# A change to a kernel

A Trainium2 kernel in raw Bass. Each change is traced through the code before it is run; then its result is given, and at the end why.

## The inputs

From the reference program:

~~~python
D_MODEL = 1024
BATCH = 1
SEQ = 512
DEPTH = 1
GRID_W = 64
CTX_LEN = 256
N_MIXERS = 2
N_A_LAYERS = (DEPTH + N_MIXERS - 1) // N_MIXERS
N_B_LAYERS = DEPTH // N_MIXERS
POOL_WINDOWS = (2, 4, 8, 16)
POOL_GROUPS = 4
POOL_GROUP_DIM = D_MODEL // POOL_GROUPS
NA_HEADS = 16
NA_HEAD_DIM = D_MODEL // NA_HEADS
WIN_H = 8
WIN_W = 16
COL_BAND = 2 * WIN_W
D_FF = 2816
CONV_W = 3
ADA_CHUNKS = 6
EPS = 1e-6
NEG_INF = -1e30
DEPTH_2 = 2
CHUNK = 64
Q_BLOCK = 128
N_HEADS = 16
HEAD_DIM = 64
D_ATT = N_HEADS * HEAD_DIM
SSM_GROUP = 16
D_SSM = D_MODEL
N_GROUPS = D_SSM // SSM_GROUP
STATE = 64
_FF_RAW = -(-8 * D_MODEL // 3)
D_FF_2 = -(-_FF_RAW // 256) * 256
N_FOX = (DEPTH_2 + 1) // 2
N_S5 = DEPTH_2 // 2
DT_MIN = 1e-3
DT_MAX = 1e-1
_drawn_inputs = setup_inputs
def setup_inputs(seed=0):
    out = dict(first_inputs(seed))
    for name, value in second_inputs(seed + 1).items():
        if name != "x":
            out[name + "_2"] = value
    return out
def setup_inputs(seed=0):
    import zlib
    import numpy as np
    out = dict(_drawn_inputs(seed))
    spreads = {}
    factors = {'ffn_conv_b': 3.846,
     'fox_q_gain_2': 4.061,
     'fox_k_gain_2': 4.102,
     's5_lam_re_2': 200.0,
     'mix_post_gain_2': 2.757,
     'ffn_post_gain_2': 3.717,
     's5_log_dt_2': 37.28,
     's5_lam_im_2': 34.456,
     's5_b_re_2': 48.048,
     's5_b_im_2': 48.224,
     's5_c_re_2': 48.864,
     's5_c_im_2': 48.12}
    for name, (base, spread) in spreads.items():
        noise = np.random.default_rng([zlib.crc32(name.encode()), seed]).standard_normal(out[name].shape)
        drawn = base * np.exp(spread * noise) if base else spread * noise
        out[name] = jnp.asarray(drawn.astype(out[name].dtype))
    for name, factor in factors.items():
        out[name] = (out[name] * factor).astype(out[name].dtype)
    return out
~~~

## The kernel

This version passes the check below. Parts that the changes do not touch are left out, as marked.

~~~python
from contextlib import ExitStack
import numpy as np
import concourse.bass as bass
from concourse import mybir
P = 128
F32 = mybir.dt.float32
F32R = mybir.dt.float32r
BF16 = mybir.dt.bfloat16
ALU = mybir.AluOpType
ACT = mybir.ActivationFunctionType
D = 1024
T = 512
TB = T // P
KT = D // P
# ... lines 15 to 46 left out
LEAD = 3
# ... lines 48 to 92 left out
def build(nc, dram, out):
    with ExitStack() as ctx:
# ... lines 95 to 108 left out
        hh = at("hh", [KT, T], F32R, h_at)
        hl = at("hl", [KT, T], F32R, h_at + 4 * KT * T)
# ... lines 111 to 254 left out
        bank = [ctx.enter_context(nc.psum_tensor(f"bank{i}", [P, T], F32)) for i in range(8)]
# ... lines 256 to 267 left out
        lo_done = sem("lo_done")
        slot_mm = sem("slot_mm")
# ... lines 270 to 341 left out
        sqh_done = sem("sqh_done")
        qf_done = sem("qf_done")
# ... lines 344 to 440 left out
        def _(sp):
            def ring_free(n):
                if n >= RING:
                    sp.wait_ge(slot_mm, n - RING + 1)
# ... lines 445 to 530 left out
            def down_loads(first, dn, t0=None):
                for idx in range(DNS):
                    load_down(first, idx, dn)
                    if t0 is not None:
# ... lines 535 to 591 left out
            sp.wait_ge(slot_mm, S_S5I - TAIL)
# ... lines 593 to 650 left out
        def _(act):
            own = Tally(act, act_own)
            def hi(n):
                if n >= SLOTS:
                    return
                act.wait_ge(raw_full[n % RING], RAW_LANDED[n])
                if n < S_UP1:
                    act.wait_ge(pool_ws, n + 1)
                act.activation(w_hi[:, n % RING, :], raw[:, n % RING, :], ACT.Copy).then_inc(hi_done, 1)
# ... lines 660 to 666 left out
            def squares_a(q, n_last):
                act.wait_ge(slot_mm, n_last + 1)
# ... lines 669 to 673 left out
            def evict_h(q, b):
                for h in range(2):
                    act.wait_ge(t_mm, 8 * q + 2 * b + h + 1)
                    src = bank_a(q, 2 * (b % 2) + h)[:, :]
                    act.activation(h_view(hh, q, b, h), t_view(src, q), ACT.Copy).then_inc(hh_done, 1)
            def boundary(q, first):
                for b in range(TB):
                    if b == TB - 1 and q != LAST:
                        hi(first + 1)
# ... lines 683 to 695 left out
                    if q == 0 and b == 2:
                        hi(first)
# ... lines 698 to 712 left out
                hi(first + 2)
# ... lines 714 to 719 left out
            def conv_up(first, f, base):
                for j in range(HT):
# ... lines 722 to 726 left out
                    for s in range(2):
                        hi(n + s + LEAD)
                        act.wait_ge(slot_mm, n + s + 1)
# ... lines 730 to 735 left out
            def silu_up(first, f, base):
                for j in range(HT):
                    n = first + 2 * j
                    hi(n + LEAD)
                    act.wait_ge(slot_mm, n + 1)
# ... lines 741 to 743 left out
                    hi(n + 1 + LEAD)
# ... lines 745 to 757 left out
            def down(q, first, t0=None):
                for idx in range(DNS):
                    hi(first + idx + LEAD)
# ... lines 761 to 764 left out
                    act.wait_ge(slot_mm, first + idx + 1)
                    if idx == HALF_DN - 1:
                        squares_a(q, first + idx)
                    if t0 is not None:
# ... lines 769 to 771 left out
                hi(first + DNS)
# ... lines 773 to 784 left out
            def startup():
# ... lines 786 to 793 left out
                           .then_inc(xt_done, 1)
                act.wait_ge(vec_mm, 1)
                act.activation(vec_t[0:ADA_B, :], bank[0][0:ADA_B, 0:P], ACT.Copy).then_inc(vec_done, 1)
                act.wait_ge(xt_done, 2 * TB)
                for b in range(TB):
                    own.add(act.activation(junk_x[:, :], xt[:, b, :], ACT.Square, scale=1 / 32,
                                           accum_out=ss_x[:, b:b + 1]))
                    own.settle()
                act.activation(std2[:, :], ss_x[:, :], ACT.Sqrt, bias=eps[:, 0:1]).then_inc(std_x, 1)
                act.wait_ge(r_x, 1)
                act.wait_ge(xf_mm, 2 * TB)
                for b in range(TB):
                    act.activation(u[:, b, :], xt[:, b, :], ACT.Copy, scale=rn2[:, b:b + 1]).then_inc(xr_done, 1)
                act.wait_ge(band_done, 1)
                act.activation(band_hi[:, :, :, :], band_f[:, :, :, :], ACT.Copy).then_inc(bandh_done, 1)
                bc_copy(0, gpost, 2)
                bc_copy(1, gpre, 4)
                for n in range(2):
                    hi(S_POOL + n)
                act.wait_ge(bc_mm, 2)
                for b in range(TB):
                    act.wait_ge(u_done, b + 1)
                    act.activation(u_hi[:, b, :], u[:, b, :], ACT.Copy).then_inc(uh_done, 1)
                act.wait_ge(bandl_done, 1)
                for k in range(KT):
                    act.wait_ge(win_mm, k + 1)
                    act.activation(hh[:, k, :], bank[k][:, :], ACT.Copy).then_inc(vh_done, 1)
                bc_copy(2, gpost, 0)
                squares_a(0, S_POOL)
                bc_copy(3, gpre, 4)
                bc_copy(4, gsh, 6)
                boundary(0, S_UP1)
            def attend_exp(jj):
                for part, heads in enumerate((WIDE, REST)):
                    act.wait_ge(mx_done, 2 * jj + part + 1)
                    for h, qb in heads:
                        r = row_at(h, qb)
                        act.activation(prob[:, h, P_AT[qb]:P_AT[qb] + P * (qb + 1)], s_at(h, qb), ACT.Exp,
                                       bias=nmax[:, r], accum_out=rsum[:, r]).then_inc(exp_done, 1)
            def attend_pt(jj):
                if jj:
                    act.wait_ge(pv_mm, jj)
                for t, (src, dst) in enumerate(t_parts(pt_hi)):
                    act.wait_ge(pt_mm, 5 * jj + t + 1)
                    act.activation(dst, src, ACT.Copy).then_inc(pth_done, 1)
            def head_scale(nxt, t):
                act.wait_ge(hs_mm, 2 * nxt + t + 1)
                act.activation(hr[:, t, :], HS_BANK[t][:, :], ACT.Ln, bias=eps[:, 0:1]).then_inc(ln_done, 1)
                act.wait_ge(ln_done, 2 * nxt + t + 1)
                act.activation(hr[:, t, :], hr[:, t, :], ACT.Exp, scale=-0.5).then_inc(hr_done, 1)
            def values_out(f, n):
                act.wait_ge(slot_mm, n + 1)
                for b in range(TB):
                    src = (bank_b(1, b) if f == 0 else bank_a(1, b))[:, :].rearrange("p (j c) -> p j c", j=4)
                    act.activation(vo_hi[:, 4 * f + 1:4 * f + 5, P * b:P * b + P], src, ACT.Copy).then_inc(vv_hi, 1)
            def fox():
                for idx in range(KT):
                    hi(S_V + idx + LEAD)
                    if idx == 4:
                        act.wait_ge(wf_in, 16 * 8)
                        act.activation(wf_hi[:, :, :], wf_raw[:, :, :], ACT.Copy).then_inc(wf_split, 1)
                    if idx == 5:
                        values_out(0, S_V + 3)
                values_out(1, S_V + KT - 1)
                act.preload_act_table_set("natural_log_exp_and_others")
                act.wait_ge(z_ready, 1)
                lz = cums[0:CR, :]
                own.add(act.activation(lz, f_z[0:CR, :], ACT.Abs))
                own.settle()
                own.add(act.activation(lz, lz, ACT.Exp, scale=-1.0))
                own.settle()
                act.activation(lz, lz, ACT.Ln, bias=1.0).then_inc(f_act, 1)
                for i in range(-1, KT):
                    n = S_QKG + 3 * (i + 1)
                    nxt = i + 1 if i + 1 < KT else None
                    if i >= 0:
                        attend_exp(i)
                    hi(n + LEAD)
                    if nxt is not None:
                        act.wait_ge(slot_mm, n + 1)
# ... lines 874 to 889 stand in the diff
                        act.activation(gsig[:, nxt % 2, :], bank[0][:, :], ACT.Sigmoid).then_inc(g_done, 1)
                        act.preload_act_table_set("natural_log_exp_and_others")
                prime(ACT.Sqrt)
                for idx in range(5, KT):
                    hi(S_FO + idx)
                squares_a(2, S_FO + 3)
                hi(S_UP2)
                boundary(2, S_UP2)
            def evict_u(i):
                act.wait_ge(slot_mm, S_S5I + i + 1)
                act.activation(us[:, i, :], bank[4 + i % 2][:, :], ACT.Copy).then_inc(ut_done, 1)
                act.wait_ge(ut_done, i + 1)
                act.dma_start(u_dram[i], us[:, i, :]).then_inc(u_out, 16)
            def u_read(i):
                act.wait_ge(u_out, 16 * (i + 1))
                if i >= 2:
                    act.wait_ge(st_mm, i - 1)
                act.dma_start(ub[:, i, :].rearrange("p (g j) -> p g j", g=8),
                              u_dram[i].rearrange("(g c) (s j) -> (c s) g j", c=CH, s=BLK)).then_inc(ub_in[i % 2], 16)
            def gelu(i):
                act.wait_ge(out_mm, i + 1)
                act.wait_ge(u_out, 16 * (i + 1))
                act.activation(ye[:, i, :], bank[i % 4][:, :], ACT.Gelu_apprx_tanh).then_inc(ye_done, 1)
            def high_y(i):
                act.wait_ge(y_in[i % 4], 16 * BLK * (i // 4 + 1))
                act.activation(hh[:, i, :], yfm[:, i, :], ACT.Copy).then_inc(yh_done, 1)
            def gate(m):
                act.wait_ge(slot_mm, S_GLU + m + 1)
                if m >= 2:
                    act.wait_ge(z_done, m - 1)
                act.activation(by_block(sg[:, m % 2, :]), by_place(glu_bank(m)[:, :]), ACT.Sigmoid).then_inc(sig_done, 1)
            def s5():
                hi(S_S5I + LEAD)
                for i in range(6):
                    evict_u(i)
                    hi(S_S5I + i + 1 + LEAD)
                    u_read(i)
                gelu(0)
                gelu(1)
                y_write(act, 1)
                y_read(act, 1)
                evict_u(6)
                hi(S_GLU + 2)
                u_read(6)
                evict_u(7)
                u_read(7)
                high_y(0)
                high_y(1)
                hi(S_GLU + 3)
                gelu(2)
                gelu(3)
                y_write(act, 3)
                hi(S_GLU + 4)
                y_read(act, 3)
                high_y(2)
                high_y(3)
                gelu(4)
                gelu(5)
                y_write(act, 5)
                y_read(act, 5)
                gelu(6)
                gelu(7)
                y_write(act, 7)
                high_y(4)
                high_y(5)
                y_read(act, 7)
                high_y(6)
                high_y(7)
                prime(ACT.Sigmoid)
                for m in range(KT):
                    gate(m)
                    hi(S_GLU + m + 5)
                prime(ACT.Sqrt)
                for idx in range(5, KT):
                    hi(S_S5O + idx)
                squares_a(4, S_S5O + 3)
                hi(S_UP3)
                boundary(4, S_UP3)
            startup()
            conv_up(S_UP1, 0, BANK_B[0])
# ... lines 970 to 977 left out
        def _(dve):
            own = Tally(dve, dve_own)
            def lo(n):
# ... lines 981 to 983 left out
                dve.tensor_tensor(w_lo[:, n % RING, :], raw[:, n % RING, :], w_hi[:, n % RING, :].bitcast(F32),
                                  ALU.subtract).then_inc(lo_done, 1)
# ... lines 986 to 988 left out
            def ts(out_, a, s1, s2, op0, op1=None):
                own.add(dve.tensor_scalar(out_, a, s1, s2, op0) if op1 is None else
# ... lines 991 to 1001 left out
            def low_h(q, b):
                for h in range(2):
                    dve.wait_ge(hh_done, 8 * q + 2 * b + h + 1)
                    src = bank_a(q, 2 * (b % 2) + h)[:, :]
                    dve.tensor_tensor(h_view(hl, q, b, h), t_view(src, q), h_view(hh, q, b, h).bitcast(F32),
# ... lines 1007 to 1086 left out
            def conv_up(first, f, base):
                for j in range(HT):
                    n = first + 2 * j
                    for s in range(2):
                        lo(n + s + LEAD)
# ... lines 1092 to 1109 left out
            def silu_up(first, f, base):
                for j in range(HT):
                    n = first + 2 * j
                    lo(n + LEAD)
                    dve.wait_ge(act_done, HT * f + j + 1)
                    dve.wait_ge(slot_mm, n + 2)
# ... lines 1116 to 1120 left out
                    lo(n + 1 + LEAD)
# ... lines 1122 to 1136 left out
            def start_tables(t0):
                dve.wait_ge(slot_mm, S_DN1 if t0 == 0 else S_DN2)
# ... lines 1139 to 1179 left out
            def down(q, first, t0=None):
                if t0 is not None:
                    start_tables(t0)
                for idx in range(DNS):
                    lo(first + idx + LEAD)
                    if t0 is not None:
# ... lines 1186 to 1216 left out
                for part, heads in enumerate((WIDE, REST)):
                    dve.wait_ge(exp_done, 2 * QB * jj + (2 if part == 0 else 2 * QB))
                    r = slice(0, 2) if part == 0 else slice(2, 8)
                    own.add(dve.reciprocal(rinv[:, r], rsum[:, r]))
                    own.settle()
                    for h, qb in heads:
                        pr = prob[:, h, P_AT[qb]:P_AT[qb] + P * (qb + 1)]
                        dve.tensor_scalar(pr, pr, rinv[:, row_at(h, qb)], None, ALU.mult).then_inc(p_done, 1)
            def pt_split(jj):
                for t, ((src, hi_), (_, lo_)) in enumerate(zip(t_parts(pt_hi), t_parts(pt_lo))):
                    dve.wait_ge(pth_done, 5 * jj + t + 1)
                    dve.tensor_tensor(lo_, src, hi_.bitcast(F32), ALU.subtract).then_inc(pt_done, 1)
            def copy_qk(nxt, t, n):
                dve.wait_ge(sqh_done, 2 * nxt + t + 1)
                dve.tensor_copy(qf[:, t, :], bank[t][:, :]).then_inc(qf_done, 1)
            def make_qk(nxt, t):
                dve.wait_ge(qf_done, 2 * nxt + t + 1)
                dve.wait_ge(hr_done, 2 * nxt + t + 1)
                own.add(dve.scalar_tensor_tensor(qf[:, t, :], qf[:, t, :], qk_gain[:, t:t + 1], hr[:, t, :],
                                                 ALU.mult, ALU.mult))
                own.settle()
                own.add(dve.tensor_copy(qk[:, 2 * t, :], qf[:, t, :]))
                own.settle()
                dve.tensor_tensor(qk[:, 2 * t + 1, :], qf[:, t, :], qk[:, 2 * t, :].bitcast(F32), ALU.subtract)\
                   .then_inc(qk_done, 1)
            def values_low(f):
                for b in range(TB):
                    dve.wait_ge(vv_hi, TB * f + b + 1)
                    cols = slice(P * b, P * b + P)
                    src = (bank_b(1, b) if f == 0 else bank_a(1, b))[:, :].rearrange("p (j c) -> p j c", j=4)
                    dve.tensor_tensor(vo_lo[:, 4 * f + 1:4 * f + 5, cols], src,
                                      vo_hi[:, 4 * f + 1:4 * f + 5, cols].bitcast(F32), ALU.subtract).then_inc(vv_done, 1)
            def forget():
                dve.wait_ge(f_mm, 1)
                z, lf, one, c = f_z[0:CR, :], f_lf[0:CR, :], f_one[0:CR, :], cums[0:CR, :]
                dve.tensor_scalar(z, bank[3][0:CR, :], bf_col[0:CR, 0:1], None, ALU.add).then_inc(z_ready, 1)
                own.add(dve.memset(one, 1.0))
                dve.wait_ge(z_ready, 1)
                ts(lf, z, 0.0, None, ALU.min)
                dve.wait_ge(f_act, 1)
                tt(lf, lf, c, ALU.subtract)
                own.add(dve.tensor_tensor_scan(c, one, lf, 0.0, ALU.mult, ALU.add))
                own.settle()
                ts(z, c, -1.0, None, ALU.mult)
                own.add(dve.tensor_copy(c_tab[0:CR, :], z))
                own.settle()
                for first in (2 * HEADS, HD + 2 * HEADS):
                    low = slice(first, first + HEADS)
                    dve.tensor_tensor(c_tab[low, :], f_z[low, :], c_tab[low, :].bitcast(F32), ALU.subtract)\
                       .then_inc(sel_done, 1)
            def fox():
                own.add(dve.memset(bf_col[:, :], 0.0))
                dve.wait_ge(slot_mm, S_V)
                dve.memset(wf_raw[:, :, :], 0.0).then_inc(wf_zero, 1)
                own.add(dve.tensor_scalar(qk_gain[:, 0:1], vec[:, QK_GAIN:QK_GAIN + 1], HD ** -0.5, None, ALU.mult))
                own.add(dve.tensor_copy(qk_gain[:, 1:2], vec[:, QK_GAIN + 1:QK_GAIN + 2]))
                tt(selcol[0:CR, :], ident[0:CR, 0:HEADS], ident[0:CR, 2 * HEADS:3 * HEADS], ALU.add)
                for c in (HD, HD + 2 * HEADS):
                    tt(selcol[0:CR, :], selcol[0:CR, :], ident[0:CR, c:c + HEADS], ALU.add)
                dve.tensor_copy(sel[0:CR, :, :], selcol[0:CR, :].unsqueeze(2).to_broadcast([CR, HEADS, P]))\
                   .then_inc(sel_done, 1)
                for idx in range(KT):
                    lo(S_V + idx + LEAD)
                    if idx == 4:
                        dve.wait_ge(wf_split, 1)
                        dve.tensor_tensor(wf_lo[:, :, :], wf_raw[:, :, :], wf_hi[:, :, :].bitcast(F32), ALU.subtract)\
                           .then_inc(wf_split, 1)
                    if idx == 5:
                        values_low(0)
                values_low(1)
                forget()
                for i in range(-1, KT):
                    n = S_QKG + 3 * (i + 1)
                    nxt = i + 1 if i + 1 < KT else None
                    if i >= 1:
                        head_out(i - 1)
                    if i >= 0:
                        row_max(i)
                    lo(n + LEAD)
                    if i >= 0:
# ... lines 1297 to 1309 stand in the diff
                for idx in range(5, KT):
                    lo(S_FO + idx)
                early_half(2)
                lo(S_UP2)
                boundary(2, S_UP2)
            def recurrence(i):
                p, x = i % 2, xs[:, i % 4, :, :, :].rearrange("p t r j -> p t (r j)")
                b = bank[6 + p][:, :].rearrange("p (t c) -> p t c", t=2)
                shape = [P, 2, 4 * NBLK]
                cos = turn[:, p, 0, :].unsqueeze(1).to_broadcast(shape)
                sin = turn[:, p, 1, :].unsqueeze(1).to_broadcast(shape)
                same, cross = t_same[:, :, :], t_cross[:, :, :]
                dve.wait_ge(st_mm, i + 1)
                dve.wait_ge(turn_in[p], 16 * (i // 2 + 1))
                own.add(dve.tensor_tensor(same, b, cos, ALU.mult))
                own.add(dve.tensor_tensor(cross, b[:, ::-1, :], sin, ALU.mult))
                own.settle()
                dve.sem_inc(rotated, 1)
                own.add(dve.tensor_tensor(same[:, 0, :], same[:, 0, :], cross[:, 0, :], ALU.add))
                own.add(dve.tensor_tensor(same[:, 1, :], same[:, 1, :], cross[:, 1, :], ALU.subtract))
                own.settle()
                for t in range(2):
                    for r in range(4):
                        cols = slice(NBLK * r, NBLK * r + NBLK)
                        decay = mag8[:, 4 * i + r:4 * i + r + 1].to_broadcast([P, NBLK])
                        own.add(dve.tensor_tensor_scan(cross[:, t, cols], decay, same[:, t, cols], 0.0, ALU.mult, ALU.add))
                own.settle()
                if i >= 4:
                    dve.wait_ge(out_mm, i - 3)
                own.add(dve.tensor_tensor(same, cross, cos, ALU.mult))
                own.add(dve.tensor_tensor(x, cross[:, ::-1, :], sin, ALU.mult))
                own.settle()
                own.add(dve.tensor_tensor(x[:, 0, :], same[:, 0, :], x[:, 0, :], ALU.subtract))
                own.add(dve.tensor_tensor(x[:, 1, :], same[:, 1, :], x[:, 1, :], ALU.add))
                own.settle()
                dve.sem_inc(rec_done, 1)
            def gate(m):
                dve.wait_ge(sig_done, m + 1)
                z = sg[:, m % 2, :]
                own.add(dve.tensor_tensor(by_block(z), by_block(z), by_place(yfm[:, m, :]), ALU.mult))
                own.settle()
                own.add(dve.tensor_copy(z_hi[:, m, :], z))
                own.settle()
                dve.tensor_tensor(z_lo[:, m, :], z, z_hi[:, m, :].bitcast(F32), ALU.subtract).then_inc(z_done, 1)
            def s5():
                for i in range(KT):
                    lo(S_S5I + i + LEAD)
                    if i >= 2:
                        recurrence(i - 2)
                lo(S_GLU + 3)
                recurrence(KT - 2)
                lo(S_GLU + 4)
                recurrence(KT - 1)
                for m in range(KT):
                    gate(m)
                    lo(S_GLU + m + 5)
                for idx in range(5, KT):
                    lo(S_S5O + idx)
                early_half(4)
                lo(S_UP3)
                boundary(4, S_UP3)
            def startup():
                own.add(dve.memset(eps[:, :], EPS))
                own.add(dve.memset(ones_f[:, :], 1.0))
                own.add(dve.memset(blk64[:, :], 0.0))
                own.settle()
                for h in range(2):
                    own.add(dve.memset(blk64[HD * h:HD * h + HD, HD * h:HD * h + HD], 1.0 / HD))
                own.settle()
                dve.sem_inc(consts, 1)
                dve.wait_ge(small_in, 16)
                dve.wait_ge(csil_done, 1)
                modulation(0)
                scaled(amp1, SC1, "mix_pre_g", 1.0)
                dve.wait_ge(std_x, 1)
                dve.reciprocal(rn2[:, :], std2[:, :]).then_inc(r_x, 1)
                dve.wait_ge(ident_done, 1)
                dve.wait_ge(xf_mm, 2 * TB)
                diagonal(diag_amp1, amp1[:, :])
                modulation(1)
# ... lines 1390 to 1420 left out
                for k in range(KT):
                    dve.wait_ge(vh_done, k + 1)
                    dve.tensor_tensor(hl[:, k, :], bank[k][:, :], hh[:, k, :].bitcast(F32), ALU.subtract)\
# ... lines 1424 to 1449 left out
        def _(pool):
# ... lines 1451 to 1454 left out
            def ts(out_, a, s1, s2, op0, op1=None):
                own.add(pool.tensor_scalar(out_, a, s1, s2, op0) if op1 is None else
# ... lines 1457 to 1586 left out
            for i in range(KT):
                pool.wait_ge(yh_done, i + 1)
                pool.tensor_tensor(hl[:, i, :], yfm[:, i, :], hh[:, i, :].bitcast(F32), ALU.subtract).then_inc(y_done, 1)
        @block.tensor
        def _(pe):
# ... lines 1592 to 1595 left out
            def fm_part(n, dst, rh, rl, k0, k1):
                s = n % RING
                for k in range(k0, k1):
                    mm = passes(dst, w_hi[:, s, P * k:P * k + P], w_lo[:, s, P * k:P * k + P], rh[:, k, :], rl[:, k, :],
                                k == 0, k == KT - 1)
                return mm
            def fm_slot(n, dst, rh, rl):
                pe.wait_ge(lo_done, n + 1)
                fm_part(n, dst, rh, rl, 0, KT).then_inc(slot_mm, 1)
# ... lines 1605 to 1630 left out
            def tail(q, slots, k0, kts, ah, al):
                for b in range(TB):
                    for i, n in enumerate(slots):
                        if b == 0:
                            pe.wait_ge(lo_done, n + 1)
# ... lines 1636 to 1640 left out
                        elif b == TB - 1:
                            mm.then_inc(slot_mm, 1)
# ... lines 1643 to 1645 left out
                pe.sem_inc(slot_mm, 1)
# ... lines 1647 to 1649 left out
            def half_fm(q, n, dst, half, k0, k1):
# ... lines 1651 to 1655 left out
                for k in range(k0, k1):
                    if k % 4 == 0:
                        pe.wait_ge(hl_done, 8 * q + 4 * half + 3 + k // 4)
                    mm = passes(part(dst[:, :]), w_hi[:, s, P * k:P * k + P], w_lo[:, s, P * k:P * k + P],
                                part(hh[:, k, :]), part(hl[:, k, :]), half == 0 and k == 0, half == 1 and k == KT - 1)
                return mm
            def first_slots(q, n, dsts):
                pe.wait_ge(lo_done, n + 1)
                pe.wait_ge(yb_done, TB * (q + 1))
                half_fm(q, n, dsts[0], 0, 0, KT)
                pe.wait_ge(lo_done, n + 2)
# ... lines 1667 to 1669 left out
                for i in range(2):
                    half_fm(q, n + i, dsts[i], 1, 0, KT).then_inc(slot_mm, 1)
# ... lines 1672 to 1679 left out
            def up(q, f, first):
                base = BANK_B[q]
                first_slots(q, first, [bank[base], bank[base + 1]])
                for i in range(2, UPS):
# ... lines 1684 to 1690 left out
                    fm_slot(first + i, bank[base + i % 4][:, :], hh, hl)
# ... lines 1692 to 1714 left out
            def down(q, f, first, t0=None):
                def tables_after(idx):
                    if t0 is not None:
# ... lines 1718 to 1727 left out
                def before_b(idx):
                    if idx == 0:
# ... lines 1730 to 1733 left out
                        if t0 is not None:
# ... lines 1735 to 1739 left out
                if t0 is not None:
# ... lines 1741 to 1743 left out
            def half_slot(n, idx, banks, before):
                pe.wait_ge(lo_done, n + 1)
# ... lines 1746 to 1750 left out
                mm.then_inc(slot_mm, 1)
            def startup():
# ... lines 1753 to 1784 left out
                pe.wait_ge(lo_done, S_POOL + 1)
                for b in range(TB):
                    mm = pool_slot(0, b, bank_a(0, b)[:, :])
                mm.then_inc(slot_mm, 1)
                pe.wait_ge(lo_done, S_POOL + 2)
# ... lines 1790 to 1793 left out
                pe.sem_inc(slot_mm, 1)
# ... lines 1795 to 1799 left out
            def pool_slot(s, b, dst):
                cols = slice(P * b, P * b + P)
                for g in range(2):
                    for k in range(2):
                        w = slice(2 * P * (2 * g + k), 2 * P * (2 * g + k) + 2 * P)
                        mm = passes(dst[:, 2 * P * g:2 * P * g + 2 * P], hh[:, 4 * s + 2 * g + k, cols],
                                    hl[:, 4 * s + 2 * g + k, cols], w_hi[:, s, w], w_lo[:, s, w],
# ... lines 1807 to 1828 left out
                two_scores(jj, 1, 0).then_inc(s_mm, 1)
            def transposes(jj):
                pe.wait_ge(p_done, 2 * QB * (jj + 1))
                def block_row(h, kb):
                    for qb in range(kb, QB):
                        at_ = P_AT[qb] + P * kb
                        mm = pe.transpose(t_at(h, kb)[:, P * (qb - kb):P * (qb - kb) + P], prob[:, h, at_:at_ + P],
                                          ident[:, :])
                    return mm
                block_row(0, 0).then_inc(pt_mm, 1)
                block_row(1, 0).then_inc(pt_mm, 1)
                for h in range(2):
                    block_row(h, 1)
                    block_row(h, 3).then_inc(pt_mm, 1)
                block_row(0, 2)
                block_row(1, 2).then_inc(pt_mm, 1)
            def values(jj):
                pe.wait_ge(pt_done, 5 * (jj + 1))
                for h in range(2):
                    for kb in range(QB):
                        c, w = PT_AT[kb], T - P * kb
                        cols = slice(P * kb, P * kb + P)
                        mm = passes(pv_bank(jj, h)[:, P * kb:T], vo_hi[:, jj + 1, cols], vo_lo[:, jj + 1, cols],
                                    pt_hi[:, h, c:c + w], pt_lo[:, h, c:c + w], kb == 0, kb == QB - 1)
                mm.then_inc(pv_mm, 1)
            def forget_logits():
                pe.wait_ge(wf_split, 2)
                pe.wait_ge(vv_done, TB)
                for k in range(KT):
                    mm = passes(bank[3][:, :], wf_hi[:, k, :], wf_lo[:, k, :], hh[:, k, :], hl[:, k, :],
                                k == 0, k == KT - 1)
                mm.then_inc(f_mm, 1)
            def head_sum(nxt, t):
                pe.wait_ge(sqh_done, 2 * nxt + t + 1)
                pe.matmul(HS_BANK[t][:, :], blk64[:, :], sq[:, t, :], start=True, stop=True).then_inc(hs_mm, 1)
            def out_part(idx, blocks, last=False):
                n = S_FO + idx
                for k in range(2):
                    kk = 2 * idx + k
                    for b in blocks:
                        mm = tm_part(n, k, b, bank_a(2, b)[:, :], vo_hi[:, kk, :], vo_lo[:, kk, :], kk == 0, kk == KT - 1)
                return mm
            def fox():
                def value_part(idx, k, blocks):
                    f, kk = idx // 4, 2 * (idx % 4) + k
                    for b in blocks:
                        dst = (bank_b(1, b) if f == 0 else bank_a(1, b))[:, :]
                        mm = tm_part(S_V + idx, k, b, dst, hh[:, kk, :], hl[:, kk, :], kk == 0, kk == KT - 1)
                    return mm
                pe.wait_ge(lo_done, S_V + 1)
                pe.wait_ge(yb_done, 2 * TB)
                pe.wait_ge(hl_done, 8 + 4)
                value_part(0, 0, (0, 1))
                value_part(0, 1, (0, 1))
                pe.wait_ge(lo_done, S_V + 2)
                value_part(1, 0, (0, 1))
                transpose_block(1, TB - 1)
                value_part(1, 1, (0, 1))
                pe.wait_ge(hl_done, 8 + 8)
                for idx in range(2):
                    value_part(idx, 0, (2, 3))
                    value_part(idx, 1, (2, 3)).then_inc(slot_mm, 1)
                for idx in range(2, KT):
                    pe.wait_ge(lo_done, S_V + idx + 1)
                    value_part(idx, 0, range(TB))
                    value_part(idx, 1, range(TB)).then_inc(slot_mm, 1)
                forget_logits()
                for i in range(-1, KT):
                    n = S_QKG + 3 * (i + 1)
                    nxt = i + 1 if i + 1 < KT else None
                    if i == 0:
                        pe.wait_ge(sel_done, 3)
                        pe.wait_ge(ident_done, 2)
                    if i >= 0:
                        scores(i)
                    if nxt is None:
                        break
                    if nxt:
                        pe.wait_ge(g_done, nxt)
                    else:
# ... lines 1909 to 1914 stand in the diff
                    if i >= 1:
                        pe.wait_ge(o_done, i)
# ... lines 1917 to 1927 stand in the diff
                fox_out()
            def fox_out():
                pe.wait_ge(qf_done, 2 * KT)
                pe.wait_ge(g_done, KT)
                pe.wait_ge(ln_done, 2 * KT)
                pe.wait_ge(o_done, KT - 1)
                for idx in range(3):
                    pe.wait_ge(lo_done, S_FO + idx + 1)
                    out_part(idx, (0, 1))
                transposes(KT - 1)
                values(KT - 1)
                for idx in range(3):
                    out_part(idx, (2, 3)).then_inc(slot_mm, 1)
                pe.wait_ge(lo_done, S_FO + 4)
                pe.wait_ge(o_done, KT)
                out_part(3, range(TB)).then_inc(slot_mm, 1)
                tail(2, range(S_FO + 4, S_FO + KT), 0, KT, lambda k: vo_hi[:, k, :], lambda k: vo_lo[:, k, :])
            def states(i):
                p = i % 2
                pe.wait_ge(ub_in[i % 2], 16 * (i // 2 + 1))
                pe.wait_ge(w1_in[p], 16 * (i // 2 + 1))
                if i >= 2:
                    pe.wait_ge(rotated, i - 1)
                for g in range(8):
                    for t in range(2):
                        c = 4 * NBLK * t + NBLK * (g // 2)
                        mm = pe.matmul(bank[6 + p][rows(g), c:c + NBLK], w1[:, p, t, g // 2, rows(g)],
                                       ub[:, i, NBLK * g:NBLK * g + NBLK], start=True, stop=True)
                mm.then_inc(st_mm, 1)
            def inside(i):
                p = i % TABS
                pe.wait_ge(w3_in[p], 16 * BLK * (i // TABS + 1))
                if i >= 4:
                    pe.wait_ge(ye_done, i - 3)
                for g in range(8):
                    mm = pe.matmul(bank[i % 4][:, NBLK * g:NBLK * g + NBLK], w3[:, p, by_half(g), :],
                                   ub[:, i, NBLK * g:NBLK * g + NBLK], start=g == 0, stop=False, skip_group_check=True)
                mm.then_inc(w3_mm, 1)
            def across_one(i, g, t):
                return pe.matmul(bank[i % 4][:, NBLK * g + 1:NBLK * g + NBLK], q2[rows(g), i % TABS, t, g // 2, :],
                                 xs[rows(g), i % 4, t, g // 2, 0:NBLK - 1],
                                 start=False, stop=g >= 6 and t == 1, skip_group_check=True)
            def across_two(i):
                for j in (i, i + 1):
                    pe.wait_ge(q2_in[j % TABS], 16 * (j // TABS + 1))
                pe.wait_ge(rec_done, i + 2)
                for swap in range(2):
                    for r4 in range(4):
                        for t in range(2):
                            across_one(i + swap, 2 * r4, t)
                            mm = across_one(i + 1 - swap, 2 * r4 + 1, t)
                    mm.then_inc(out_half, 1)
                    pe.wait_ge(out_half, i + swap + 1)
                pe.sem_inc(out_mm, 2)
            def glu_part(ms, k0, k1):
                pe.wait_ge(y_done, k1)
                for m in ms:
                    if k0 == 0:
                        pe.wait_ge(lo_done, S_GLU + m + 1)
                        if m < 2:
                            pe.wait_ge(ut_done, 7 + m)
                        elif m < 4:
                            pe.wait_ge(rotated, 5 + m)
                        else:
                            pe.wait_ge(ye_done, m + 1)
                    mm = fm_part(S_GLU + m, glu_bank(m)[:, :], hh, hl, k0, k1)
                    if k1 == KT:
                        mm.then_inc(slot_mm, 1)
            def s5():
                first_slots(3, S_S5I, [bank[4], bank[5]])
                for i in range(2, KT):
                    if i >= 2:
                        pe.wait_ge(ut_done, i - 1)
                    fm_slot(S_S5I + i, bank[4 + i % 2][:, :], hh, hl)
                    if i >= 2:
                        states(i - 2)
                    if i in (4, 6):
                        inside(i - 4)
                        inside(i - 3)
                    if i in (5, 7):
# ... lines 2008 to 2025 left out
                for idx in range(4):
                    n = S_S5O + idx
                    pe.wait_ge(lo_done, n + 1)
# ... lines 2029 to 2034 left out
                    mm.then_inc(slot_mm, 1)
# ... lines 2036 to 2117 left out
~~~

## The check

Each version is built for the chip and then run in the instruction-level simulator with its race detector on. The run must end, and the outputs must be finite and agree with the reference within bounds. A version can fail by a data race, a semaphore race, a deadlock, NaN or inf, wrong values, a read of memory that it has not written, or a refusal by the build. The simulator fills memory that was never written with NaN and refuses most reads of bytes that still belong to an earlier tile.

## Change 1, to the kernel above

~~~diff
--- before.py
+++ after.py
@@ -874,16 +874,15 @@
                         if nxt:
                             act.wait_ge(qk_done, 2 * nxt)
                         act.activation(sq[:, 0, :], bank[0][:, :], ACT.Square).then_inc(sqh_done, 1)
+                    if i >= 0:
+                        attend_pt(i)
                     hi(n + 1 + LEAD)
                     if nxt is not None:
                         head_scale(nxt, 0)
                         act.wait_ge(slot_mm, n + 2)
                         act.activation(sq[:, 1, :], bank[1][:, :], ACT.Square).then_inc(sqh_done, 1)
-                    if i >= 0:
-                        attend_pt(i)
-                    if nxt is not None:
+                        hi(n + 2 + LEAD)
                         head_scale(nxt, 1)
-                        hi(n + 2 + LEAD)
                         act.wait_ge(slot_mm, n + 3)
                         if nxt >= 2:
                             act.wait_ge(o_done, nxt - 1)
@@ -1297,13 +1296,12 @@
                         normalize(i)
                     if nxt is not None:
                         copy_qk(nxt, 0, n)
+                    if i >= 0:
+                        pt_split(i)
                     lo(n + 1 + LEAD)
                     if nxt is not None:
                         make_qk(nxt, 0)
                         copy_qk(nxt, 1, n + 1)
-                    if i >= 0:
-                        pt_split(i)
-                    if nxt is not None:
                         lo(n + 2 + LEAD)
                         make_qk(nxt, 1)
                 head_out(KT - 1)
@@ -1909,6 +1907,8 @@
                         pe.wait_ge(vv_done, 2 * TB)
                         pe.wait_ge(z_ready, 1)
                     fm_slot(n, bank[0][:, :], hh, hl)
+                    if i >= 0:
+                        transposes(i)
                     pe.wait_ge(lo_done, n + 2)
                     if nxt:
                         pe.wait_ge(ln_done, 2 * nxt)
@@ -1917,11 +1917,12 @@
                     fm_part(n + 1, bank[1][:, :], hh, hl, 0, 4)
                     head_sum(nxt, 0)
                     fm_part(n + 1, bank[1][:, :], hh, hl, 4, KT).then_inc(slot_mm, 1)
-                    if i >= 0:
-                        transposes(i)
+                    pe.wait_ge(lo_done, n + 3)
+                    pe.wait_ge(qf_done, 2 * nxt + 1)
+                    fm_part(n + 2, bank[0][:, :], hh, hl, 0, 4)
                     pe.wait_ge(qf_done, 2 * nxt + 2)
                     head_sum(nxt, 1)
-                    fm_slot(n + 2, bank[0][:, :], hh, hl)
+                    fm_part(n + 2, bank[0][:, :], hh, hl, 4, KT).then_inc(slot_mm, 1)
                     if i >= 0:
                         pe.wait_ge(ln_done, 2 * nxt + 2)
                         values(i)
~~~

### Trace

1. Hunks in order.
- ACT: `attend_pt(i)` moves from after the second Square to before `hi(n + 1 + LEAD)`; `hi(n + 2 + LEAD)` moves ahead of `head_scale(nxt, 1)`. This touches `pt_hi`, `w_hi`, `pt_mm`, `pth_done`, `hi_done`.
- DVE: `pt_split(i)` moves ahead of `lo(n + 1 + LEAD)`, `make_qk(nxt, 0)` and `copy_qk(nxt, 1, n + 1)`. This touches `pt_lo`, `pt_done`.
- PE: `transposes(i)` moves to just after `fm_slot(n)`, before the `lo_done n+2`, `ln_done 2*nxt` and `o_done i` waits.
- PE: slot n+2 is split in halves k 0..3 and 4..7 of bank[0], with `head_sum(nxt, 1)` between. It gains `lo_done n+3` and `qf_done 2*nxt+1`.

2. Is the split slot complete? `fm_slot` was a wait on `lo_done n+1` for its slot, then k 0..KT, then one increment. For slot n+2 that wait is `pe.wait_ge(lo_done, n + 3)`, present. `start` comes at k == 0, `stop` at k == 7, and `slot_mm` rises once, on the last half. The count is unchanged.

3. Is bank[0] free at the first half? Its readers are Square 0 (ACT) and `copy_qk(nxt, 0)` (DVE). The copy waits `sqh_done 2*nxt+1` and raises `qf_done` to 2*nxt+1, which PE now awaits. For nxt = 0 that is 1, for nxt = 4 it is 9, for nxt = 7 it is 15. Both reads are over.

4. Could `head_sum(nxt, 1)`, with `start=True`, clear bank[0]'s bits halfway? The Trainium skill's PSUM page says a first matmul clears the bits of its whole bank. `HS_BANK` is left out. However, the old code wrote bank[0] straight after `head_sum(nxt, 1)` with no wait for the Ln read of `HS_BANK[1]`; if the two were one bank, that passing version would have raced. So `HS_BANK[1]` is not bank[0]. If it is bank[1], `qf_done 2*nxt+2` covers both of its readers. If it is the bank of `HS_BANK[0]`, that same count follows Square 1, issued after `head_scale(nxt, 0)` had waited on its own `ln_done`.

5. Which banks can `t_at` use? The old transposes ran while bank[0] might still be uncopied, bank[1] held fresh k, and `HS_BANK[0]` might be unread by Ln. None can be a `t_at` bank. The new place has less live data: bank[0] full, bank[1] not yet started. Score banks: `transposes` waits `p_done 2*QB*(i+1)`, which follows every Exp read.

6. The transposes now precede `o_done i`. Could they hit a pv bank being read? Definitions are left out. DVE issues `head_out(i - 1)` before `row_max(i)` and `normalize(i)`, and `p_done` comes from `normalize(i)`. VectorE is a strict FIFO by the skill's tensor page, so even a shared bank would be read first. The old `o_done` wait still stands before bank[1] is rewritten.

7. Deadlock, middle trip i = 3, nxt = 4, n = S_QKG+12. PE: scores(3), slot n, transposes needing `p_done` 32. DVE gives these after `lo(n+3)`, whose `hi` ACT issues after `attend_exp(3)`; neither needs slot n+1. ACT: slot n done, Square 0, then `attend_pt(3)` needs `pv_mm` 3 (values(2), earlier on PE) and `pt_mm` 16..20. PE has issued those without waiting on anything ACT does later. DVE: `copy_qk(4, 0)` needs `sqh_done` 9, issued before `attend_pt`; `pt_split` follows `pth_done`. PE `head_sum(4, 0)` needs the same 9. ACT then takes `hs_mm` 9, Square 1; DVE `qf_done` 10; PE finishes n+2; ACT Ln 1; values(3) has `pt_done` 20. No cycle.

8. Does the earlier `hi(n+5)` block or overwrite? SP loads after `slot_mm >= m-RING+1`. In the last trip n = S_FO, the old ACT ran `hi(S_FO+4)` before `attend_pt(7)`, while slot S_FO completes only after values(7). The old version passes, so RING is at least 5. Then `hi(n+5)` needs `slot_mm` at most n+1, already met by Square 1's wait on n+2. SP's intervening waits are left out.

9. First trip i = -1: `transposes`, `attend_pt` and `pt_split` are skipped; `lo_done S_QKG+3` comes from `lo(S_V+7+3)`, enough. Last trip i = 7: ACT and DVE still call `attend_pt(7)` and `pt_split(7)`; PE breaks and `fox_out` transposes. Their move ahead of `hi`/`lo` of S_FO+4 removes one dependence and puts those splits behind `transposes(7)`, but `fox_out` needs slot S_FO+4 only in `tail`, after it.

10. Buffers: `pt_hi` is rewritten after `pv_mm jj`, and `pt_lo` after `pth_done`, which follows it. `prob` is rewritten after `mx_done` of the next trip, behind scores(i+1) on PE, where matmuls complete in program order. `qk` is rewritten only after `hr_done`, itself behind `head_sum` and so behind scores(i). `sq`, `qf` and `hr` keep their waits.

11. Weighing: no fault was found. The riskiest access is the early first half into bank[0], closed by `pe.wait_ge(qf_done, 2 * nxt + 1)`. Residual doubt lies in the omitted bank maps and SP waits. A pass is forecast.

Verdict before the run: it passes the check (chance of passing: 91 in 100).

### Result

The version passed the check.

## Why change 1 passed

A near version failed with a data race:

~~~text
PsumBankConflict: PSUM bank conflict (core 0): PE WRITE(bank0) and the earlier DVE READ(bank0) both use PSUM bank 0, partitions 0-31, and nothing orders them: the earlier instruction is DVE instruction #569 and engine PE is only synchronized with DVE instructions through #559.
Prior Instruction I-3980 : DVE TensorCopy wait:S[sqh_done]>=1 out=[dt.float32@qf_138_set:[[1024, 128], [1, 512]]] in=[dt.float32@bank0_set:[[512, 128], [1, 512]]]  update:S[qf_done]++1
[cut]
~~~

From that version to this one:

~~~diff
--- before.py
+++ after.py
@@ -1919,4 +1919,5 @@
                     fm_part(n + 1, bank[1][:, :], hh, hl, 4, KT).then_inc(slot_mm, 1)
                     pe.wait_ge(lo_done, n + 3)
+                    pe.wait_ge(qf_done, 2 * nxt + 1)
                     fm_part(n + 2, bank[0][:, :], hh, hl, 0, 4)
                     pe.wait_ge(qf_done, 2 * nxt + 2)
~~~

The easiest place to break is PSUM bank 0, which holds slot n until both readers finish and then receives slot n+2. The change moves `fm_part(n + 2, bank[0][:, :], hh, hl, 0, 4)` ahead of `pe.wait_ge(qf_done, 2 * nxt + 2)`, the wait that stood before the whole of that slot in the kernel before the change.

The early half is safe because of `pe.wait_ge(qf_done, 2 * nxt + 1)`. That count is raised by `copy_qk(nxt, 0, n)`, the DVE read of bank 0. The copy itself waits for `sqh_done` at 2*nxt+1, so the ACT Square of bank 0 is over too.

The near version lacks only this line. Its message names a PE write to bank 0 against DVE instruction #569, the TensorCopy with `wait:S[sqh_done]>=1` and `update:S[qf_done]++1`. That is the first trip, nxt = 0, where the missing count is 1. There `head_sum(nxt, 0)` waits only for `sqh_done`, which orders the ACT read and not the DVE copy. PE was synchronized with DVE only through #559.

The deciding rule is the message's: both accesses use one bank and nothing orders them. The Trainium skill's PSUM page also says that two engines on one bank and quadrant at once collide.

The trace in hindsight. The forecast was right. Step 3 decided it: it names Square 0 and `copy_qk(nxt, 0)` as the readers of bank[0] and closes both with `qf_done` at 2*nxt+1, giving 1, 9 and 15 for nxt = 0, 4 and 7, which recount correctly. Steps 4, 5 and 8 leaned on the omitted `HS_BANK`, `t_at` and SP code, inferring limits from the passing version. Step 5 does not treat the move of `transposes(i)` ahead of `ln_done 2*nxt`; the `p_done` wait covers it, since ACT issues those Ln operations before `attend_exp(i)`. The pass settles the doubts over bank maps and SP waits for the simulator only; a chip was not run.

To carry over. When part of a matmul slot is moved ahead of a wait so that it refills a PSUM bank earlier, list every engine that still reads that bank and check that a wait before the first moved matmul covers each one; a semaphore raised by one reader does not cover another reader that merely waits on it.
